# A change to a kernel

A Trainium2 kernel in Tile for eight cores. Each change is traced through the code before it is run; then its result is given, and at the end why.

## The inputs

From the reference program:

~~~python
D_MODEL = 1024
BATCH = 1
SEQ = 1024
DEPTH = 1
CHUNK = 64
Q_BLOCK = 128
SPARSE_Q_BLOCK = 64
D_MIX = D_MODEL
A_HEADS = 4
A_QK_DIM = 64
A_V_DIM = 2 * A_QK_DIM
A_WIDTH = A_HEADS * A_V_DIM
A_QK_WIDTH = A_HEADS * 2 * A_QK_DIM
B_HEADS = 8
B_HEAD_DIM = 64
B_WIDTH = B_HEADS * B_HEAD_DIM
IDX_HEADS = 4
IDX_DIM = 64
TOPK_MAX = 256
N_BUCKETS = 32
MAX_DISTANCE = 128
N_BIAS_HEADS = A_HEADS + B_HEADS
EPS = 1e-6
SPLIT_SIZES = (A_QK_WIDTH, A_QK_WIDTH, A_WIDTH, A_WIDTH,
               B_WIDTH, B_WIDTH, B_WIDTH, B_WIDTH,
               IDX_HEADS * IDX_DIM, IDX_DIM, IDX_HEADS)
D_IN_PROJ = sum(SPLIT_SIZES)
kernel_name = "hybrid_diffattn_dsa_streaming_block"
_drawn_inputs = setup_float32
def setup_float32(seed: int = 0) -> dict:
    key = jax.random.key(0)
    ks = jax.random.split(key, 12)
    f32 = jnp.float32
    x = jax.random.normal(ks[0], (BATCH, SEQ, D_MODEL), f32)
    norm_w = 1.0 + 0.01 * jax.random.normal(ks[1], (DEPTH, D_MODEL), f32)
    w_in = jax.random.normal(ks[2], (DEPTH, D_MODEL, D_IN_PROJ), f32) * D_MODEL ** -0.5
    w_out = jax.random.normal(ks[3], (DEPTH, D_MIX, D_MODEL), f32) * D_MIX ** -0.5
    lambda_q1 = 0.1 * jax.random.normal(ks[4], (DEPTH, A_QK_DIM), f32)
    lambda_k1 = 0.1 * jax.random.normal(ks[5], (DEPTH, A_QK_DIM), f32)
    lambda_q2 = 0.1 * jax.random.normal(ks[6], (DEPTH, A_QK_DIM), f32)
    lambda_k2 = 0.1 * jax.random.normal(ks[7], (DEPTH, A_QK_DIM), f32)
    subln_w = 1.0 + 0.01 * jax.random.normal(ks[8], (DEPTH, A_V_DIM), f32)
    rel_bias = 0.5 * jax.random.normal(ks[9], (N_BUCKETS, N_BIAS_HEADS), f32)
    final_norm_w = 1.0 + 0.01 * jax.random.normal(ks[10], (D_MODEL,), f32)
    return {"x": x, "norm_w": norm_w, "w_in": w_in, "w_out": w_out,
            "lambda_q1": lambda_q1, "lambda_k1": lambda_k1,
            "lambda_q2": lambda_q2, "lambda_k2": lambda_k2,
            "subln_w": subln_w, "rel_bias": rel_bias, "final_norm_w": final_norm_w}
def setup_float32(seed=0):
    import zlib
    import numpy as np
    out = dict(_drawn_inputs(seed))
    spreads = {}
    factors = {'norm_w': 6.452,
     'lambda_k1': 5.597,
     'lambda_q2': 5.953,
     'subln_w': 8.0,
     'final_norm_w': 5.843}
    for name, (base, spread) in spreads.items():
        noise = np.random.default_rng([zlib.crc32(name.encode()), seed]).standard_normal(out[name].shape)
        drawn = base * np.exp(spread * noise) if base else spread * noise
        out[name] = __import__('jax').numpy.asarray(drawn.astype(out[name].dtype))
    for name, factor in factors.items():
        out[name] = (out[name] * factor).astype(out[name].dtype)
    return out
def setup_inputs():
    return {k: jnp.asarray(v).astype(jnp.bfloat16) for k, v in setup_float32(0).items()}
~~~

## The kernel

This version passes the check below.

~~~python
from contextlib import ExitStack
import numpy as np
import ml_dtypes
import concourse.bass as bass
from concourse import mybir
from concourse.libnrt import PhysicalAddress
from concourse.replica_groups import get_dma_mask_from_physical, logical_to_physical_core_id
F32 = mybir.dt.float32
F16 = mybir.dt.float16
BF = mybir.dt.bfloat16
ACT = mybir.ActivationFunctionType
ALU = mybir.AluOpType
AX = mybir.AxisListType
GROUPS = [list(range(8))]
BUCKET_STEPS = [(-90, 14), (-63, 13), (-45, 12), (-31, 11), (-22, 10), (-15, 9), (-11, 8), (-7, 7), (-6, 6),
                (-5, 5), (-4, 4), (-3, 3), (-2, 2), (-1, 1), (0, 0), (1, 17), (2, 18), (3, 19), (4, 20), (5, 21),
                (6, 22), (7, 23), (8, 24), (12, 25), (16, 26), (23, 27), (32, 28), (46, 29), (64, 30), (91, 31)]
NEG = -60000.0
OFF = dict(aq=0, ak=512, av=1024, ag=1536, bq=2048, bk=2560, bv=3072, bg=3584, idx=4096)
ROUNDS = 7
SHR = 2.0 ** -40
TIE = 1e-30
def input_shard_spec():
    return {}
def _bucket_onehot():
    rel = np.arange(-255, 129)
    b = np.full(rel.shape, 15)
    for start, v in BUCKET_STEPS:
        b[rel >= start] = v
    e = np.zeros((32, rel.size), np.float32)
    e[b, np.arange(rel.size)] += 1.0
    e[15, :] -= 1.0
    return e.astype(ml_dtypes.bfloat16)
def _row_table():
    R = ROUNDS
    ulp = 2.0 ** -16
    steps = [65540]
    for _ in range(R):
        steps.append(-(-steps[-1] // 3))
    steps = steps[1:] + steps[-1:]
    tab = np.zeros((8, 128, 8 + 4 * R), np.float32)
    for c in range(8):
        for p in range(128):
            ext = c * 128 + 64 + (64 if p >= 64 else 0)
            if ext > 256:
                f = 256.0 / ext
                a, b = 1.01 * np.sqrt(f / (1 - f)), 1.01 * np.sqrt((1 - f) / f)
            else:
                a, b = 17.0, 0.5
            tab[c, p, 0:7] = (ext, -1.0 / ext, -(1 + 2e-6) / ext, 1.0 / (a + b), a / (a + b),
                              steps[0] * ulp + ulp / 4, 2 * steps[0] * ulp + ulp / 4)
    for r in range(R):
        tab[:, :, 8 + 4 * r:10 + 4 * r] = steps[r] * ulp
        for j in range(2):
            tab[:, :, 10 + 4 * r + j] = (j + 1) * (steps[r + 1] - steps[r]) * ulp
    return tab
def kernel(tc, ins, outs):
    nc = tc.nc
    V, S, G, T, D = nc.vector, nc.scalar, nc.gpsimd, nc.tensor, nc.sync
    x, w_in, w_out = ins["x"], ins["w_in"], ins["w_out"]
    out = outs[0]
    eye = np.eye(128, dtype=np.float32)
    c_idh = nc.inline_tensor(np.concatenate([eye, eye[::-1]], 1).astype(np.float16), "c_idh")
    c_oneh = nc.inline_tensor(_bucket_onehot(), "c_oneh")
    c_row = nc.inline_tensor(_row_table(), "c_row")
    c_iota = nc.inline_tensor(np.broadcast_to(np.arange(1024, dtype=np.float16), (128, 1024)).copy(), "c_iota")
    bias_dram = nc.dram_tensor("bias_scratch", [12, 384], F16)
    pid_s = nc.sync.partition_id()
    pid_t = nc.tensor.partition_id()
    wv = w_in[0].rearrange("(k p) e -> p k e", p=128)
    with tc.sbuf_pool(name="per", bufs=1) as per, tc.sbuf_pool(name="wk", bufs=2) as wk, \
            tc.sbuf_pool(name="sm", bufs=4) as sm:
        early = ExitStack()
        ps = early.enter_context(tc.psum_pool(name="ps", bufs=2))
        pt = early.enter_context(tc.psum_pool(name="pt", bufs=2))
        po = early.enter_context(tc.psum_pool(name="po", bufs=2))
        def P(shape, dt, name, tag=None):
            return per.tile(shape, dt, name=name, tag=tag or name)
        xown = P([128, 1024], BF, "xown")
        D.dma_start(out=xown[:], in_=x[0][bass.ds(pid_s * 128, 128), :])
        nwb = P([128, 1024], BF, "nwb", "g_nwb")
        D.dma_start(out=nwb[:], in_=ins["norm_w"][0].partition_broadcast(128))
        idhx = P([128, 256], F16, "idhx")
        D.dma_start(out=idhx[:], in_=c_idh[:, :])
        idh, exh = idhx[:, 0:128], idhx[:, 128:256]
        widx = P([128, 8, 324], BF, "widx", "g_widx")
        D.dma_start(out=widx[:, :, 256:324], in_=wv[:, :, 4352:4420])
        D.dma_start(out=widx[:, :, 0:256], in_=wv[:, :, 4096:4352])
        rowt = P([128, 8 + 4 * ROUNDS], F32, "rowt")
        D.dma_start(out=rowt[:], in_=c_row[bass.ds(pid_s, 1), :, :].rearrange("o p f -> (o p) f"))
        iota = P([128, 1024], F16, "iota")
        D.dma_start(out=iota[:], in_=c_iota[:, :])
        oneh = P([32, 384], BF, "oneh")
        D.dma_start(out=oneh[:], in_=c_oneh[:, :])
        relb = P([32, 12], BF, "relb")
        D.dma_start(out=relb[:], in_=ins["rel_bias"][:, :])
        wkq = P([128, 8, 256], BF, "wkq")
        for dst, off in ((0, OFF["bk"]), (64, OFF["ak"]), (128, OFF["bq"]), (192, OFF["aq"])):
            D.dma_start(out=wkq[:, :, dst:dst + 64], in_=wv[:, :, bass.ds(pid_s * 64 + off, 64)])
        mhalf = P([128, 8], F32, "mhalf")
        G.memset(mhalf[:], -0.5)
        kAll = P([128, 8, 1024], F16, "kAll", "g_kAll")
        qAll = P([128, 8, 128], F16, "qAll")
        QB = P([128, 4, 128], F16, "QB")
        V.memset(kAll[64:128], 0.0)
        V.memset(qAll[64:128], 0.0)
        V.memset(QB[64:128], 0.0)
        pb = po.tile([128, 512], F32, name="o")
        T.matmul(pb[0:12, 0:384], lhsT=relb[:], rhs=oneh[:], start=True, stop=True)
        bsb = P([12, 384], F16, "bsb")
        S.copy(out=bsb[:], in_=pb[0:12, 0:384])
        D.dma_start(out=bias_dram[:, :], in_=bsb[:])
        junk = wk.tile([128, 1024], BF, name="junk")
        r_ = P([128, 1], F32, "r_")
        S.activation(out=junk[:], in_=xown[:], func=ACT.Square, accum_out=r_[:])
        V.tensor_scalar(out=r_[:], in0=r_[:], scalar1=1.0 / 1024, scalar2=1e-6, op0=ALU.mult, op1=ALU.add)
        G.tensor_tensor(out=r_[:], in0=r_[:], in1=mhalf[:, 0:1], op=ALU.pow)
        h32 = P([128, 1024], F32, "h32", "g_h32")
        hhi = P([128, 1024], F16, "hhi", "g_hhi")
        hlo = P([128, 1024], F16, "hlo", "g_hlo")
        hT = P([128, 8, 128], F16, "hT")
        lT = P([128, 8, 128], F16, "lT", "g_lT")
        tph = pt.tile([128, 8, 128], F16, name="tp", tag="t")
        tpl = pt.tile([128, 8, 128], F16, name="tp", tag="t")
        for n in range(2):
            sl = slice(n * 512, (n + 1) * 512)
            V.scalar_tensor_tensor(out=h32[:, sl], in0=xown[:, sl], scalar=r_[:], in1=nwb[:, sl], op0=ALU.mult, op1=ALU.mult)
            S.copy(out=hhi[:, sl], in_=h32[:, sl])
            for k in range(n * 4, n * 4 + 4):
                T.transpose(tph[:, k, :], hhi[:, k * 128:(k + 1) * 128], idh)
            V.tensor_tensor(out=hlo[:, sl], in0=h32[:, sl], in1=hhi[:, sl], op=ALU.subtract)
            V.tensor_copy(out=hT[:, n * 4:n * 4 + 4, :], in_=tph[:, n * 4:n * 4 + 4, :])
            for k in range(n * 4, n * 4 + 4):
                T.transpose(tpl[:, k, :], hlo[:, k * 128:(k + 1) * 128], idh)
            S.copy(out=lT[:, n * 4:n * 4 + 4, :], in_=tpl[:, n * 4:n * 4 + 4, :])
        kp = po.tile([128, 512], F32, name="o")
        for g, src in enumerate((hT, lT)):
            for k in range(8):
                T.matmul(kp[:, 0:68], lhsT=src[:, k, :], rhs=widx[:, k, 256:324], start=(g == 0 and k == 0), stop=(g == 1 and k == 7))
        khl = P([128, 128], F16, "khl")
        iw = P([128, 4], F32, "iw")
        S.copy(out=khl[:, 0:64], in_=kp[:, 0:64])
        V.tensor_tensor(out=khl[:, 64:128], in0=kp[:, 0:64], in1=khl[:, 0:64], op=ALU.subtract)
        V.tensor_copy(out=iw[:], in_=kp[:, 64:68])
        tpk = pt.tile([128, 8, 128], F16, name="tp", tag="t")
        T.transpose(tpk[:, 0, :], khl[:], idh)
        kidx = P([128, 128], F16, "kidx")
        V.tensor_copy(out=kidx[:], in_=tpk[:, 0, :])
        KA3 = P([128, 8, 128], F16, "KA")
        KA = KA3[:].rearrange("p r f -> p (r f)")
        hA, hB = P([128, 8, 512], F16, "hA"), P([128, 8, 512], F16, "hB")
        with tc.collective(replica_groups=GROUPS, shared_outs=[KA3[:], hA[:], hB[:]], sems=3) as cc:
            ra, rb, rc = cc.sems
            ib = cc.remote_dma_broadcast_einops(hA[:], hT[:, 0:4, :].rearrange("p k q -> p (k q)"), remote_sem=rb, repeat="R p f -> S p R f")
            ia = cc.remote_dma_broadcast_einops(KA3[:], kidx[:], remote_sem=ra, repeat="R p f -> S p R f")
            ic = cc.remote_dma_broadcast_einops(hB[:], hT[:, 4:8, :].rearrange("p k q -> p (k q)"), remote_sem=rc, repeat="R p f -> S p R f")
            cc.wait_inc(rb, ib, acquire=[hA[:]])
            cc.wait_inc(ra, ia, acquire=[KA3[:]])
            cc.wait_inc(rc, ic, acquire=[hB[:]])
        hv = [t_[:].rearrange("p r (k q) -> p r k q", k=4) for t_ in (hA, hB)]
        wo = P([128, 8, 1024], BF, "wo")
        wvg = P([128, 8, 320], BF, "wvg")
        G.tensor_copy(out=wvg[:, 0, 0:1], in_=hB[:, 0, 0:1])
        for dst, n, off in ((0, 128, (pid_s // 2) * 128 + OFF["av"]), (128, 64, pid_s * 64 + OFF["bv"]),
                            (192, 64, pid_s * 64 + OFF["ag"]), (256, 64, pid_s * 64 + OFF["bg"])):
            D.dma_start(out=wvg[:, :, dst:dst + n], in_=wv[:, :, bass.ds(off, n)])
        hank = P([128, 256], F16, "hank")
        src = bias_dram[bass.ds(pid_s // 2, 1), :]
        D.dma_start(out=hank[:], in_=bass.AP(src.tensor, src.offset, [[1, 128], [1, 256]]))
        G.memset(hank[64:128, 192:256], NEG)
        bd = bias_dram[:, :]
        hankB = P([128, 8, 256], F16, "hankB")
        D.dma_start(out=hankB[:], in_=bass.AP(bd.tensor, 4 * 384, [[1, 128], [384, 8], [1, 256]]))
        lamt = P([128, 4, 64], BF, "lamt")
        subw = P([128, 128], BF, "subw")
        fnw = P([128, 1024], BF, "fnw")
        G.tensor_copy(out=subw[:, 0:1], in_=hB[:, 0, 0:1])
        G.tensor_copy(out=fnw[:, 0:1], in_=hB[:, 0, 0:1])
        G.tensor_copy(out=wo[:, 0, 0:1], in_=hB[:, 0, 0:1])
        D.dma_start(out=subw[:], in_=ins["subln_w"][0].partition_broadcast(128))
        D.dma_start(out=wo[:], in_=w_out[0].rearrange("(k p) e -> p k e", p=128))
        D.dma_start(out=fnw[:], in_=ins["final_norm_w"][:].partition_broadcast(128))
        qp = po.tile([128, 512], F32, name="o")
        for g, src in enumerate((hT, lT)):
            for k in range(8):
                T.matmul(qp[:, 0:256], lhsT=src[:, k, :], rhs=widx[:, k, 0:256], start=(g == 0 and k == 0), stop=(g == 1 and k == 7))
        qd = P([128, 4, 128], F16, "qd")
        ql = P([128, 4, 64], F16, "ql")
        q3 = qp[:, 0:256].rearrange("p (h d) -> p h d", h=4)
        S.copy(out=qd[:, :, 0:64], in_=q3)
        S.copy(out=qd[:, :, 64:128], in_=q3)
        V.tensor_tensor(out=ql[:], in0=q3, in1=qd[:, :, 0:64], op=ALU.subtract)
        tpq = pt.tile([128, 8, 128], F16, name="tp", tag="t")
        for h in range(4):
            T.transpose(tpq[:, h, :], qd[:, h, :], idh)
            T.transpose(tpq[0:64, 4 + h, :], ql[:, h, :], idh)
        QA = P([128, 4, 128], F16, "QA")
        V.tensor_copy(out=QA[:], in_=tpq[:, 0:4, :])
        S.copy(out=QB[0:64], in_=tpq[0:64, 4:8, :])
        ext = P([128, 1], F32, "ext")
        V.scalar_tensor_tensor(out=ext[:], in0=khl[:, 0:1], scalar=0.0, in1=rowt[:, 0:1], op0=ALU.mult, op1=ALU.add)
        pen = P([128, 1024], F32, "pen")
        V.tensor_scalar(out=pen[:], in0=iota[:], scalar1=ext[:], scalar2=-1e30, op0=ALU.is_ge, op1=ALU.mult)
        alw = P([128, 1024], BF, "alw")
        V.tensor_scalar(out=alw[:], in0=iota[:], scalar1=ext[:], scalar2=None, op0=ALU.is_lt)
        kk = P([128, 3], F32, "kk")
        G.memset(kk[:, 0:1], 768.0)
        G.memset(kk[:, 1:2], 512.0)
        G.memset(kk[:, 2:3], 768.0)
        E_ = mybir.EngineType
        main = ExitStack()
        main.enter_context(tc.manual_schedule(engines={E_.PE, E_.DVE, E_.Activation}))
        sc = P([128, 1024], F32, "sc", "g_sc")
        eq = P([128, 1024], F16, "eq", "g_hhi")
        s1, s2 = P([128, 2], F32, "s1"), P([128, 2], F32, "s2")
        qT, kT = P([128, 1024], F16, "qT"), P([128, 1024], F16, "kT")
        lps, pks = [], []
        def score_mm(g):
            n, h = g // 4, g % 4
            sl = slice(n * 512, (n + 1) * 512)
            lp = po.tile([128, 512], F32, name="o") if h % 2 else pt.tile([128, 512], F32, name="tp", tag="t")
            T.matmul(lp[:], lhsT=QA[:, h, :], rhs=KA[:, sl], start=True, stop=False)
            T.matmul(lp[:], lhsT=QB[:, h, :], rhs=KA[:, sl], start=False, stop=True)
            lps.append(lp)
        def score_acc(g):
            n, h = g // 4, g % 4
            sl = slice(n * 512, (n + 1) * 512)
            rl = wk.tile([128, 512], F32, name="rl", bufs=3)
            S.activation(out=rl[:], in_=lps[g][:], func=ACT.Relu)
            V.scalar_tensor_tensor(out=sc[:, sl], in0=rl[:], scalar=iw[:, h:h + 1], in1=(sc if h else pen)[:, sl], op0=ALU.mult, op1=ALU.add)
        def score_stats(n):
            sl = slice(n * 512, (n + 1) * 512)
            scm = wk.tile([128, 512], F32, name="rl", bufs=3)
            V.scalar_tensor_tensor(out=scm[:], in0=sc[:, sl], scalar=1.0, in1=alw[:, sl], op0=ALU.mult, op1=ALU.mult, accum_out=s1[:, n:n + 1])
            junk = wk.tile([128, 1024], BF, name="junk")
            S.activation(out=junk[:, 0:512], in_=scm[:], func=ACT.Square, accum_out=s2[:, n:n + 1])
            (V if n else G).tensor_scalar(out=eq[:, sl], in0=sc[:, sl], scalar1=0.0, scalar2=None, op0=ALU.is_equal)
        def kq_mm(i):
            if i % 16 == 0:
                pks.append(ps.tile([128, 1024], F32, name="s"))
            n, k, c0 = i % 16 // 8, i % 8, i // 16 * 128
            T.matmul(pks[-1][:, n * 512:(n + 1) * 512], lhsT=wkq[:, k, c0:c0 + 128], rhs=hv[k // 4][:, n * 4:n * 4 + 4, k % 4, :], start=(k == 0), stop=(k == 7))
        for g in range(8):
            score_mm(g)
            if g >= 3:
                kq_mm(2 * (g - 3))
                kq_mm(2 * (g - 3) + 1)
            score_acc(g)
            if g % 4 == 3:
                score_stats(g // 4)
        for i in range(10, 32):
            kq_mm(i)
        S.copy(out=kT[:], in_=pks[0][:])
        with tc.collective(replica_groups=GROUPS, shared_outs=[kAll[0:64]], sems=1) as cc:
            (ra,) = cc.sems
            ia = cc.remote_dma_broadcast_einops(kAll[0:64], kT[0:64, :], remote_sem=ra, repeat="R p f -> S p R f")
            cc.wait_inc(ra, ia, acquire=[kAll[0:64]])
        mu, ve, isd, off = (P([128, 1], F32, n_) for n_ in ("mu", "ve", "isd", "off"))
        cj = P([128, 1024], F16, "cj")
        zr = P([128, 1024], F16, "zr", "g_hlo")
        low = P([128, 1024], F32, "low", "g_h32")
        scp = P([128, 1024], F32, "scp")
        u = P([128, 1024], F16, "u")
        cc2, bb, tp_, tq = (P([128, 2], F32, n_) for n_ in ("cc2", "bb", "tp_", "tq"))
        nb = P([128, 1], F32, "nb")
        def scan(q):
            sl = slice(q * 256, (q + 1) * 256)
            V.tensor_tensor_scan(out=zr[:, sl], data0=eq[:, sl], data1=eq[:, sl], initial=zr[:, q * 256 - 1:q * 256] if q else 0.0,
                                 op0=ALU.add, op1=ALU.bypass)
        V.tensor_scalar(out=mu[:], in0=s1[:, 0:1], scalar1=s1[:, 1:2], scalar2=rowt[:, 1:2], op0=ALU.add, op1=ALU.mult)
        V.tensor_scalar(out=ve[:], in0=s2[:, 0:1], scalar1=s2[:, 1:2], scalar2=rowt[:, 2:3], op0=ALU.add, op1=ALU.mult)
        V.scalar_tensor_tensor(out=ve[:], in0=mu[:], scalar=mu[:], in1=ve[:], op0=ALU.mult, op1=ALU.add)
        V.tensor_scalar(out=ve[:], in0=ve[:], scalar1=-1.0, scalar2=1e-30, op0=ALU.mult, op1=ALU.max)
        G.tensor_tensor(out=isd[:], in0=ve[:], in1=mhalf[:, 0:1], op=ALU.pow)
        G.tensor_scalar(out=scp[:], in0=sc[:], scalar1=SHR, scalar2=0.0, op0=ALU.mult, op1=ALU.add)
        scan(0)
        V.tensor_scalar(out=isd[:], in0=isd[:], scalar1=rowt[:, 3:4], scalar2=None, op0=ALU.mult)
        V.scalar_tensor_tensor(out=off[:], in0=mu[:], scalar=isd[:], in1=rowt[:, 4:5], op0=ALU.mult, op1=ALU.add)
        scan(1)
        S.activation(out=u[:], in_=sc[:], func=ACT.Relu, scale=isd[:], bias=off[:])
        S.activation(out=qT[:], in_=pks[1][:], func=ACT.Copy, scale=0.125)
        with tc.collective(replica_groups=GROUPS, shared_outs=[qAll[0:64]], sems=1) as cc:
            (rb,) = cc.sems
            ib = cc.remote_dma_broadcast_einops(qAll[0:64], qT[0:64, :].rearrange("p (s f) -> p s f", s=8), remote_sem=rb, rearrange="R p S f -> S p R f")
            cc.wait_inc(rb, ib, acquire=[qAll[0:64]])
        early.close()
        late = ExitStack()
        ps = late.enter_context(tc.psum_pool(name="ps2", bufs=3))
        pt = late.enter_context(tc.psum_pool(name="pt2", bufs=2))
        tcs = [rowt[:, 5:7]]
        def probe(r, on_act):
            a = tcs[-1]
            V.tensor_scalar(out=cj[:], in0=u[:], scalar1=a[:, 0:1], scalar2=None, op0=ALU.is_lt, op1=ALU.add, accum_out=cc2[:, 0:1])
            if on_act:
                jk = wk.tile([128, 1024], BF, name="junk")
                S.activation(out=jk[:], in_=u[:], func=ACT.Sign, bias=a[:, 1:2], scale=-1.0, accum_out=cc2[:, 1:2])
            else:
                V.tensor_scalar(out=cj[:], in0=u[:], scalar1=a[:, 1:2], scalar2=None, op0=ALU.is_lt, op1=ALU.add, accum_out=cc2[:, 1:2])
            V.tensor_tensor(out=tp_[:], in0=a, in1=rowt[:, 10 + 4 * r:12 + 4 * r], op=ALU.add)
        def step(r, on_act):
            V.scalar_tensor_tensor(out=bb[:], in0=cc2[:], scalar=1.0, in1=kk[:, 0:2] if on_act else kk[:, 0:3:2], op0=ALU.mult, op1=ALU.is_le, accum_out=nb[:])
            V.scalar_tensor_tensor(out=tq[:], in0=rowt[:, 8 + 4 * r:10 + 4 * r], scalar=nb[:], in1=tp_[:], op0=ALU.mult, op1=ALU.add)
            tcs.append(tq[:])
        chi, need, nd, ex, thr = (P([128, 1], F32, n_) for n_ in ("chi", "need", "nd", "ex", "thr"))
        m8, sel8 = P([128, 8], F32, "m8"), P([128, 8], F32, "sel8")
        msk = P([128, 1024], BF, "msk")
        def tie_break():
            G.tensor_scalar(out=low[:], in0=zr[:], scalar1=-TIE, scalar2=0.0, op0=ALU.mult, op1=ALU.add)
            G.tensor_tensor(out=scp[:], in0=scp[:], in1=low[:], op=ALU.add)
        def last_keys():
            jk = wk.tile([128, 1024], BF, name="junk")
            S.activation(out=jk[:], in_=u[:], func=ACT.Sign, bias=tq[:, 0:1], scale=-1.0, accum_out=chi[:])
            V.scalar_tensor_tensor(out=low[:], in0=u[:], scalar=tq[:, 0:1], in1=scp[:], op0=ALU.is_ge, op1=ALU.subtract, reverse1=True)
            V.max(out=m8[:], in_=low[:])
            V.tensor_scalar(out=need[:], in0=chi[:], scalar1=0.5, scalar2=-257.0, op0=ALU.mult, op1=ALU.add)
            V.tensor_scalar(out=nd[:], in0=need[:], scalar1=7.0, scalar2=0.0, op0=ALU.min, op1=ALU.max)
            V.tensor_tensor(out=ex[:], in0=nd[:], in1=need[:], op=ALU.subtract)
            V.scalar_tensor_tensor(out=sel8[:], in0=iota[:, 0:8], scalar=nd[:], in1=m8[:], op0=ALU.is_equal, op1=ALU.mult, accum_out=thr[:])
            V.tensor_scalar(out=ex[:], in0=ex[:], scalar1=TIE, scalar2=None, op0=ALU.mult)
            V.tensor_scalar(out=thr[:], in0=thr[:], scalar1=ex[:], scalar2=-1e17, op0=ALU.add, op1=ALU.max)
            for n in range(2):
                sl = slice(n * 512, (n + 1) * 512)
                V.tensor_scalar(out=msk[:, sl], in0=scp[:, sl], scalar1=thr[:], scalar2=NEG, op0=ALU.is_lt, op1=ALU.mult)
        vv = P([128, 8, 128], F16, "vv")
        vB = P([128, 8, 64], F16, "vB")
        sendA = P([128, 8, 256], F16, "sendA")
        pvs, ths = [None] * 4, [None] * 4
        def v_mm(w):
            pvs[w] = ps.tile([128, 1024], F32, name="s")
            for i in range(2):
                for k in range(8):
                    T.matmul(pvs[w][:, i * 512:i * 512 + 320], lhsT=hv[k // 4][:, 2 * w + i, k % 4, :], rhs=wvg[:, k, :], start=(k == 0), stop=(k == 7))
        def v_out(w):
            p3 = pvs[w][:].rearrange("p (a f) -> p a f", a=2)
            tt = slice(2 * w, 2 * w + 2)
            ths[w] = sm.tile([128, 2, 128], F16, name="th")
            S.copy(out=vv[:, tt, :], in_=p3[:, :, 0:128])
            S.copy(out=vB[:, tt, :], in_=p3[:, :, 128:192])
            S.activation(out=ths[w][:], in_=p3[:, :, 192:320], func=ACT.Tanh, scale=0.5)
        def v_gate(w):
            p3 = pvs[w][:].rearrange("p (a f) -> p a f", a=2)
            V.scalar_tensor_tensor(out=sendA[:, 2 * w:2 * w + 2, 128:256], in0=ths[w][:], scalar=1.0, in1=p3[:, :, 192:320], op0=ALU.add, op1=ALU.mult)
        asp, anm, asu, apr, atp, apT, aop = ([None] * 8 for _ in range(7))
        def a_s(i):
            w = (i + 1) * 128
            sp = asp[i] = ps.tile([128, 1024], F32, name="s")
            b0 = max(0, (i - 1) * 128)
            for c0 in range(0, w, 512):
                c1 = min(w, c0 + 512)
                a0, a1 = max(b0, c0), min(w, c1)
                T.matmul(sp[:, c0:c1], lhsT=qT[64:128, i * 128:(i + 1) * 128], rhs=kT[64:128, c0:c1], start=True, stop=a1 <= a0)
                if a1 > a0:
                    h0 = a0 - (i - 1) * 128
                    T.matmul(sp[:, a0:a1], lhsT=exh, rhs=hank[:, h0:h0 + a1 - a0], start=False, stop=True)
        def a_n(i):
            anm[i] = sm.tile([128, 1], F32, name="nm")
            V.tensor_reduce(out=anm[i][:], in_=asp[i][:, 0:(i + 1) * 128], axis=AX.X, op=ALU.max, negate=True)
        def a_e(i):
            apr[i] = wk.tile([128, 1024], F16, name="pr")
            asu[i] = sm.tile([128, 1], F32, name="su")
            S.activation(out=apr[i][:, 0:(i + 1) * 128], in_=asp[i][:, 0:(i + 1) * 128], func=ACT.Exp, bias=anm[i][:], accum_out=asu[i][:])
        def a_t(i):
            atp[i] = pt.tile([128, 8, 128], F16, name="tp", tag="t")
            for j in range(i + 1):
                T.transpose(atp[i][:, j, :], apr[i][:, j * 128:(j + 1) * 128], idh)
        def a_c(i):
            apT[i] = wk.tile([128, 8, 128], F16, name="pT")
            S.copy(out=apT[i][:, 0:i + 1, :], in_=atp[i][:, 0:i + 1, :])
        def a_v(i):
            aop[i] = pt.tile([128, 512], F32, name="op", tag="t")
            for j in range(i + 1):
                T.matmul(aop[i][:, 0:128], lhsT=apT[i][:, j, :], rhs=vv[:, j, :], start=(j == 0), stop=(j == i))
        def a_o(i):
            rs = sm.tile([128, 1], F32, name="rs")
            V.reciprocal(out=rs[:], in_=asu[i][:])
            V.tensor_scalar(out=sendA[:, i, 0:128], in0=aop[i][:, 0:128], scalar1=rs[:], scalar2=None, op0=ALU.mult)
        vAll = P([128, 8, 512], F16, "vAll")
        lpr, lsum, lexp, nlam = P([128, 2, 64], F32, "lpr"), P([128, 2], F32, "lsum"), P([128, 2], F32, "lexp"), P([128, 1], F32, "nlam")
        v_mm(0)
        a_s(0)
        a_s(1)
        probe(0, True)
        scan(2)
        step(0, True)
        v_out(0)
        v_mm(1)
        probe(1, True)
        scan(3)
        tie_break()
        step(1, True)
        a_n(0)
        a_n(1)
        a_e(0)
        a_e(1)
        a_t(0)
        a_s(2)
        probe(2, True)
        v_gate(0)
        step(2, True)
        v_out(1)
        a_c(0)
        a_t(1)
        a_v(0)
        a_s(3)
        v_mm(2)
        probe(3, True)
        a_n(2)
        step(3, True)
        a_c(1)
        a_e(2)
        a_o(0)
        a_v(1)
        a_t(2)
        probe(4, False)
        a_n(3)
        a_o(1)
        v_gate(1)
        step(4, False)
        a_c(2)
        a_e(3)
        v_out(2)
        a_v(2)
        a_t(3)
        a_s(4)
        v_mm(3)
        probe(5, False)
        v_gate(2)
        a_n(4)
        step(5, False)
        a_c(3)
        a_e(4)
        v_out(3)
        a_v(3)
        a_t(4)
        a_s(5)
        with tc.collective(replica_groups=GROUPS, shared_outs=[vAll[:]], sems=1) as cc:
            (ra,) = cc.sems
            ia = cc.remote_dma_broadcast_einops(vAll[:], vB[:].rearrange("p t f -> p (t f)"), remote_sem=ra, repeat="R p f -> S p R f")
            cc.wait_inc(ra, ia, acquire=[vAll[:]])
        probe(6, False)
        a_o(2)
        a_n(5)
        step(6, False)
        a_s(6)
        a_c(4)
        a_e(5)
        a_v(4)
        a_t(5)
        v_gate(3)
        a_o(3)
        last_keys()
        G.tensor_copy(out=lamt[:, :, 0:1], in_=tq[:, 0:1].unsqueeze(2).to_broadcast([128, 4, 1]))
        for i, nme in enumerate(("lambda_q1", "lambda_k1", "lambda_q2", "lambda_k2")):
            D.dma_start(out=lamt[:, i, :], in_=ins[nme][0].partition_broadcast(128))
        G.tensor_tensor(out=lpr[:], in0=lamt[:, 0::2, :], in1=lamt[:, 1::2, :], op=ALU.mult)
        sw = P([128, 128], F32, "sw")
        G.tensor_scalar(out=sw[:], in0=subw[:], scalar1=0.4, scalar2=0.0, op0=ALU.mult, op1=ALU.add)
        a_n(6)
        a_e(6)
        a_c(5)
        a_v(5)
        a_s(7)
        a_o(4)
        a_n(7)
        a_e(7)
        a_t(6)
        a_c(6)
        a_v(6)
        a_o(5)
        a_t(7)
        a_c(7)
        a_v(7)
        V.tensor_reduce(out=lsum[:], in_=lpr[:], axis=AX.X, op=ALU.add)
        S.activation(out=lexp[:], in_=lsum[:], func=ACT.Exp)
        V.tensor_scalar(out=nlam[:], in0=lexp[:, 1:2], scalar1=lexp[:, 0:1], scalar2=-0.2, op0=ALU.subtract, op1=ALU.add)
        mixA, mixB = P([128, 4, 128], F16, "mixA"), P([128, 8, 64], F16, "mixB")
        mT = P([128, 8, 128], F16, "mT")
        ad, asq = P([128, 4, 128], F32, "ad", "g_lT"), P([128, 4, 128], F32, "asq", "g_nwb")
        ams, gs = P([128, 4], F32, "ams"), P([128, 4, 128], F32, "gs", "g_hhi")
        sps, nms, sus, rss, prs, tps, pTs, ops = ([None] * 8 for _ in range(8))
        yps = []
        def b_scores(h):
            sp = sps[h] = ps.tile([128, 1024], F32, name="s")
            for n in range(2):
                T.matmul(sp[:, n * 512:(n + 1) * 512], lhsT=qAll[:, h, :], rhs=kAll[:, h, n * 512:(n + 1) * 512], start=True, stop=False)
            for w_ in range(2):
                T.matmul(sp[:, bass.ds(((pid_t + 7 + w_) % 8) * 128, 128)], lhsT=exh, rhs=hankB[:, h, w_ * 128:(w_ + 1) * 128], start=False, stop=False)
        def b_mask(h):
            for n in range(2):
                T.matmul(sps[h][:, n * 512:(n + 1) * 512], lhsT=idh, rhs=msk[:, n * 512:(n + 1) * 512], start=False, stop=True)
        def b_max(h):
            nms[h] = sm.tile([128, 1], F32, name="nm")
            V.tensor_reduce(out=nms[h][:], in_=sps[h][:], axis=AX.X, op=ALU.max, negate=True)
        def b_exp(h):
            prs[h] = wk.tile([128, 1024], F16, name="pr")
            sus[h] = sm.tile([128, 1], F32, name="su")
            S.activation(out=prs[h][:], in_=sps[h][:], func=ACT.Exp, bias=nms[h][:], accum_out=sus[h][:])
        def b_transpose(h):
            tps[h] = pt.tile([128, 8, 128], F16, name="tp", tag="t")
            for j in range(8):
                T.transpose(tps[h][:, j, :], prs[h][:, j * 128:(j + 1) * 128], idh)
        def b_copy(h):
            pTs[h] = wk.tile([128, 8, 128], F16, name="pT")
            (V.tensor_copy if h in (2, 5, 6, 7) else S.copy)(out=pTs[h][:], in_=tps[h][:])
        def b_values(h):
            ops[h] = pt.tile([128, 512], F32, name="op", tag="t")
            for j in range(8):
                T.matmul(ops[h][:, 0:64], lhsT=pTs[h][:, j, :], rhs=vAll[:, h, j * 64:(j + 1) * 64], start=(j == 0), stop=(j == 7))
        def b_out(h):
            rs = sm.tile([128, 1], F32, name="rs")
            V.reciprocal(out=rs[:], in_=sus[h][:])
            if h < 4:
                V.tensor_scalar(out=mixB[:, h, :], in0=ops[h][:, 0:64], scalar1=rs[:], scalar2=None, op0=ALU.mult)
            else:
                V.scalar_tensor_tensor(out=mixB[:, h, :], in0=ops[h][:, 0:64], scalar=rs[:], in1=recvA[:, h, 192:256], op0=ALU.mult, op1=ALU.mult)
        def project(n, k):
            for k_ in k:
                T.matmul(yps[0][:, n * 512:(n + 1) * 512], lhsT=mT[:, k_, :], rhs=wo[:, k_, n * 512:(n + 1) * 512], start=False, stop=(k_ == 7))
        def turn(src, k0, n):
            t_ = ps.tile([128, 8, 128], F16, name="s")
            for j in range(n):
                T.transpose(t_[:, j, :], src[:, j * 128:(j + 1) * 128], idh)
            return t_
        def turned(t_, k0, n, scale):
            S.activation(out=mT[:, k0:k0 + n, :], in_=t_[:, 0:n, :], func=ACT.Copy, scale=scale)
        mixBf = mixB[:].rearrange("p a b -> p (a b)")
        mixAf = mixA[:].rearrange("p a b -> p (a b)")
        def combine(step):
            if step == 1:
                V.tensor_reduce(out=ams[:], in_=asq[:], axis=AX.X, op=ALU.add)
                V.tensor_scalar(out=ams[:], in0=ams[:], scalar1=1.0 / 128, scalar2=1e-6, op0=ALU.mult, op1=ALU.add)
                G.tensor_tensor(out=ams[:], in0=ams[:], in1=mhalf[:, 0:4], op=ALU.pow)
                G.tensor_tensor(out=gs[:], in0=gs[:], in1=ad[:], op=ALU.mult)
            if step == 3:
                V.tensor_tensor(out=mixA[:], in0=gs[:], in1=ams[:].unsqueeze(2).to_broadcast([128, 4, 128]), op=ALU.mult)
        yss = P([128, 2], F32, "yss")
        z = P([128, 1024], F32, "z", "g_sc")
        yo = P([128, 1024], BF, "yo", "g_hlo")
        ynr = P([128, 1], F32, "ynr")
        for h in range(3):
            b_scores(h)
        a_o(6)
        a_o(7)
        recvA = P([128, 8, 256], F16, "recvA", "g_widx")
        with tc.collective(replica_groups=GROUPS, shared_outs=[recvA[:]], sems=1) as cc:
            (ra,) = cc.sems
            ia = cc.remote_dma_broadcast_einops(recvA[:], sendA[:], remote_sem=ra, rearrange="R p S f -> S p R f")
            cc.wait_inc(ra, ia, acquire=[recvA[:]])
        G.tensor_scalar(out=ad[:], in0=recvA[:, 1::2, 0:128], scalar1=nlam[:], scalar2=0.0, op0=ALU.mult, op1=ALU.add)
        G.tensor_tensor(out=ad[:], in0=ad[:], in1=recvA[:, 0::2, 0:128], op=ALU.add)
        G.tensor_tensor(out=asq[:], in0=ad[:], in1=ad[:], op=ALU.mult)
        for a in range(4):
            G.tensor_tensor(out=gs[:, a, :].rearrange("p (a b) -> p a b", a=2), in0=recvA[:, 2 * a:2 * a + 2, 128:192],
                            in1=sw[:].rearrange("p (a b) -> p a b", a=2), op=ALU.mult)
        for h in range(3):
            b_mask(h)
            b_max(h)
            if h < 2:
                b_exp(h)
        b_transpose(0)
        for h in range(8):
            b_copy(h)
            if h + 2 < 8:
                b_exp(h + 2)
            if h + 3 < 8:
                b_scores(h + 3)
                b_mask(h + 3)
                b_max(h + 3)
            if h == 5:
                yps.append(ps.tile([128, 1024], F32, name="s"))
                for n in range(2):
                    T.matmul(yps[0][:, n * 512:(n + 1) * 512], lhsT=idh, rhs=xown[:, n * 512:(n + 1) * 512], start=True, stop=False)
            if h in (6, 7):
                project(h - 6, range(0, 4))
            if h == 7:
                project(0, range(4, 6))
            b_values(h)
            b_out(h)
            if h + 1 < 8:
                b_transpose(h + 1)
            combine(h)
            if h == 4:
                V.tensor_tensor(out=mixB[:, 0:4, :], in0=mixB[:, 0:4, :], in1=recvA[:, 0:4, 192:256], op=ALU.mult)
            if h == 5:
                tA = turn(mixAf, 0, 4)
                turned(tA, 0, 4, 1.0)
            if h == 6:
                tB = turn(mixBf, 4, 2)
                turned(tB, 4, 2, 0.5)
        project(1, range(4, 6))
        tB = turn(mixBf[:, 256:512], 6, 2)
        turned(tB, 6, 2, 0.5)
        for n in range(2):
            project(n, range(6, 8))
        yp = yps[0]
        for n in range(2):
            sl = slice(n * 512, (n + 1) * 512)
            junk = wk.tile([128, 1024], BF, name="junk")
            S.activation(out=junk[:, 0:512], in_=yp[:, sl], func=ACT.Square, accum_out=yss[:, n:n + 1])
            V.tensor_tensor(out=z[:, sl], in0=yp[:, sl], in1=fnw[:, sl], op=ALU.mult)
        V.tensor_scalar(out=ynr[:], in0=yss[:, 0:1], scalar1=yss[:, 1:2], scalar2=1.0 / 1024, op0=ALU.add, op1=ALU.mult)
        V.tensor_scalar(out=ynr[:], in0=ynr[:], scalar1=1e-6, scalar2=None, op0=ALU.add)
        G.tensor_tensor(out=ynr[:], in0=ynr[:], in1=mhalf[:, 0:1], op=ALU.pow)
        S.activation(out=yo[:, 512:1024], in_=z[:, 512:1024], func=ACT.Copy, scale=ynr[:])
        V.tensor_scalar(out=yo[:, 0:512], in0=z[:, 0:512], scalar1=ynr[:], scalar2=None, op0=ALU.mult)
        main.close()
        late.close()
        fin = P([128, 8, 1024], BF, "fin", "g_kAll")
        with tc.collective(replica_groups=GROUPS, shared_outs=[fin[:]], sems=2) as cc:
            ra, rb = cc.sems
            for arm in tc.SwitchCoreId([mybir.EngineType.Pool, mybir.EngineType.SP]):
                rank = arm.logical % 8
                node = arm.pa.node_id
                cores = [logical_to_physical_core_id(arm.logical - rank + r, node) for r in range(8)]
                masks = [get_dma_mask_from_physical(cores[r], cores[0]) for r in range(8)]
                near = [r for r in range(1, 8) if masks[r].bit_count() == 16]
                far = [r for r in range(1, 8) if r not in near]
                if rank:
                    root = PhysicalAddress.from_phys(cores[0], node_id=node)
                    cc.remote_dma(fin[:, rank, :], yo[:], remote_sem=ra if rank in near else rb, pid=root.pnc, routing_id=root.rid, dma_engine_mask=masks[rank])
                    continue
                cc.wait_entry_barrier(synchronizes=[fin[:]])
                D.dma_start(out=out[0, 0:128, :], in_=yo[:])
                for sem, ranks in ((ra, near), (rb, far)):
                    if ranks:
                        cc.wait_inc(sem, sum(masks[r].bit_count() for r in ranks), acquire=[fin[:, r, :] for r in ranks])
                    for r in ranks:
                        D.dma_start(out=out[0, r * 128:(r + 1) * 128, :], in_=fin[:, r, :])
~~~

## The check

Each version is built for the chip and then run in the instruction-level simulator with its race detector on. The run must end, and the outputs must be finite and agree with the reference within bounds. A version can fail by a data race, a semaphore race, a deadlock, NaN or inf, wrong values, a read of memory that it has not written, or a refusal by the build. The simulator fills memory that was never written with NaN and refuses most reads of bytes that still belong to an earlier tile. Tile gives a tile its slot at its first write; tiles of one tag take their slots in the order in which the code first writes them, while other ready work may be reordered; a deadlock over slots is found when the kernel is built.

## Change 1, to the kernel above

~~~diff
--- before.py
+++ after.py
@@ -70,10 +70,9 @@
     wv = w_in[0].rearrange("(k p) e -> p k e", p=128)
     with tc.sbuf_pool(name="per", bufs=1) as per, tc.sbuf_pool(name="wk", bufs=2) as wk, \
             tc.sbuf_pool(name="sm", bufs=4) as sm:
-        early = ExitStack()
-        ps = early.enter_context(tc.psum_pool(name="ps", bufs=2))
-        pt = early.enter_context(tc.psum_pool(name="pt", bufs=2))
-        po = early.enter_context(tc.psum_pool(name="po", bufs=2))
+        late = ExitStack()
+        ps = late.enter_context(tc.psum_pool(name="ps", bufs=3))
+        pt = late.enter_context(tc.psum_pool(name="pt", bufs=2))
         def P(shape, dt, name, tag=None):
             return per.tile(shape, dt, name=name, tag=tag or name)
         xown = P([128, 1024], BF, "xown")
@@ -102,10 +101,9 @@
         kAll = P([128, 8, 1024], F16, "kAll", "g_kAll")
         qAll = P([128, 8, 128], F16, "qAll")
         QB = P([128, 4, 128], F16, "QB")
-        V.memset(kAll[64:128], 0.0)
         V.memset(qAll[64:128], 0.0)
         V.memset(QB[64:128], 0.0)
-        pb = po.tile([128, 512], F32, name="o")
+        pb = ps.tile([128, 512], F32, name="s")
         T.matmul(pb[0:12, 0:384], lhsT=relb[:], rhs=oneh[:], start=True, stop=True)
         bsb = P([12, 384], F16, "bsb")
         S.copy(out=bsb[:], in_=pb[0:12, 0:384])
@@ -115,6 +113,8 @@
         S.activation(out=junk[:], in_=xown[:], func=ACT.Square, accum_out=r_[:])
         V.tensor_scalar(out=r_[:], in0=r_[:], scalar1=1.0 / 1024, scalar2=1e-6, op0=ALU.mult, op1=ALU.add)
         G.tensor_tensor(out=r_[:], in0=r_[:], in1=mhalf[:, 0:1], op=ALU.pow)
+        for j in range(8):
+            G.memset(kAll[64:128, j, :], 0.0)
         h32 = P([128, 1024], F32, "h32", "g_h32")
         hhi = P([128, 1024], F16, "hhi", "g_hhi")
         hlo = P([128, 1024], F16, "hlo", "g_hlo")
@@ -133,7 +133,7 @@
             for k in range(n * 4, n * 4 + 4):
                 T.transpose(tpl[:, k, :], hlo[:, k * 128:(k + 1) * 128], idh)
             S.copy(out=lT[:, n * 4:n * 4 + 4, :], in_=tpl[:, n * 4:n * 4 + 4, :])
-        kp = po.tile([128, 512], F32, name="o")
+        kp = ps.tile([128, 512], F32, name="s")
         for g, src in enumerate((hT, lT)):
             for k in range(8):
                 T.matmul(kp[:, 0:68], lhsT=src[:, k, :], rhs=widx[:, k, 256:324], start=(g == 0 and k == 0), stop=(g == 1 and k == 7))
@@ -170,6 +170,7 @@
         G.memset(hank[64:128, 192:256], NEG)
         bd = bias_dram[:, :]
         hankB = P([128, 8, 256], F16, "hankB")
+        G.tensor_copy(out=hankB[:, 0, 0:1], in_=hB[:, 0, 0:1])
         D.dma_start(out=hankB[:], in_=bass.AP(bd.tensor, 4 * 384, [[1, 128], [384, 8], [1, 256]]))
         lamt = P([128, 4, 64], BF, "lamt")
         subw = P([128, 128], BF, "subw")
@@ -180,7 +181,7 @@
         D.dma_start(out=subw[:], in_=ins["subln_w"][0].partition_broadcast(128))
         D.dma_start(out=wo[:], in_=w_out[0].rearrange("(k p) e -> p k e", p=128))
         D.dma_start(out=fnw[:], in_=ins["final_norm_w"][:].partition_broadcast(128))
-        qp = po.tile([128, 512], F32, name="o")
+        qp = ps.tile([128, 512], F32, name="s")
         for g, src in enumerate((hT, lT)):
             for k in range(8):
                 T.matmul(qp[:, 0:256], lhsT=src[:, k, :], rhs=widx[:, k, 0:256], start=(g == 0 and k == 0), stop=(g == 1 and k == 7))
@@ -218,7 +219,7 @@
         def score_mm(g):
             n, h = g // 4, g % 4
             sl = slice(n * 512, (n + 1) * 512)
-            lp = po.tile([128, 512], F32, name="o") if h % 2 else pt.tile([128, 512], F32, name="tp", tag="t")
+            lp = ps.tile([128, 512], F32, name="s") if g in (1, 3, 5) else pt.tile([128, 512], F32, name="tp", tag="t")
             T.matmul(lp[:], lhsT=QA[:, h, :], rhs=KA[:, sl], start=True, stop=False)
             T.matmul(lp[:], lhsT=QB[:, h, :], rhs=KA[:, sl], start=False, stop=True)
             lps.append(lp)
@@ -283,10 +284,6 @@
             (rb,) = cc.sems
             ib = cc.remote_dma_broadcast_einops(qAll[0:64], qT[0:64, :].rearrange("p (s f) -> p s f", s=8), remote_sem=rb, rearrange="R p S f -> S p R f")
             cc.wait_inc(rb, ib, acquire=[qAll[0:64]])
-        early.close()
-        late = ExitStack()
-        ps = late.enter_context(tc.psum_pool(name="ps2", bufs=3))
-        pt = late.enter_context(tc.psum_pool(name="pt2", bufs=2))
         tcs = [rowt[:, 5:7]]
         def probe(r, on_act):
             a = tcs[-1]
@@ -377,77 +374,82 @@
         vAll = P([128, 8, 512], F16, "vAll")
         lpr, lsum, lexp, nlam = P([128, 2, 64], F32, "lpr"), P([128, 2], F32, "lsum"), P([128, 2], F32, "lexp"), P([128, 1], F32, "nlam")
         v_mm(0)
-        a_s(0)
-        a_s(1)
         probe(0, True)
         scan(2)
         step(0, True)
-        v_out(0)
+        a_s(0)
+        a_s(1)
         v_mm(1)
         probe(1, True)
         scan(3)
         tie_break()
         step(1, True)
+        v_out(0)
+        probe(2, True)
         a_n(0)
         a_n(1)
+        step(2, True)
         a_e(0)
         a_e(1)
         a_t(0)
+        a_t(1)
         a_s(2)
-        probe(2, True)
-        v_gate(0)
-        step(2, True)
+        a_s(3)
         v_out(1)
-        a_c(0)
-        a_t(1)
-        a_v(0)
-        a_s(3)
         v_mm(2)
         probe(3, True)
+        v_gate(0)
+        step(3, True)
+        a_c(0)
+        a_c(1)
+        a_v(0)
+        a_v(1)
         a_n(2)
-        step(3, True)
-        a_c(1)
+        a_n(3)
         a_e(2)
+        a_e(3)
         a_o(0)
-        a_v(1)
+        a_o(1)
         a_t(2)
-        probe(4, False)
-        a_n(3)
-        a_o(1)
-        v_gate(1)
-        step(4, False)
-        a_c(2)
-        a_e(3)
-        v_out(2)
-        a_v(2)
         a_t(3)
         a_s(4)
         v_mm(3)
+        probe(4, False)
+        v_gate(1)
+        step(4, False)
+        v_out(2)
+        a_c(2)
+        a_c(3)
+        a_v(2)
+        a_v(3)
+        a_s(5)
         probe(5, False)
+        a_n(4)
         v_gate(2)
-        a_n(4)
         step(5, False)
-        a_c(3)
         a_e(4)
         v_out(3)
-        a_v(3)
-        a_t(4)
-        a_s(5)
         with tc.collective(replica_groups=GROUPS, shared_outs=[vAll[:]], sems=1) as cc:
             (ra,) = cc.sems
             ia = cc.remote_dma_broadcast_einops(vAll[:], vB[:].rearrange("p t f -> p (t f)"), remote_sem=ra, repeat="R p f -> S p R f")
             cc.wait_inc(ra, ia, acquire=[vAll[:]])
+        a_n(5)
+        a_e(5)
+        a_o(2)
+        a_o(3)
+        a_t(4)
+        a_s(6)
+        a_t(5)
+        a_s(7)
+        a_c(4)
+        a_c(5)
+        a_v(4)
+        a_v(5)
         probe(6, False)
-        a_o(2)
-        a_n(5)
+        a_n(6)
         step(6, False)
-        a_s(6)
-        a_c(4)
-        a_e(5)
-        a_v(4)
-        a_t(5)
         v_gate(3)
-        a_o(3)
+        a_e(6)
         last_keys()
         G.tensor_copy(out=lamt[:, :, 0:1], in_=tq[:, 0:1].unsqueeze(2).to_broadcast([128, 4, 1]))
         for i, nme in enumerate(("lambda_q1", "lambda_k1", "lambda_q2", "lambda_k2")):
@@ -455,19 +457,14 @@
         G.tensor_tensor(out=lpr[:], in0=lamt[:, 0::2, :], in1=lamt[:, 1::2, :], op=ALU.mult)
         sw = P([128, 128], F32, "sw")
         G.tensor_scalar(out=sw[:], in0=subw[:], scalar1=0.4, scalar2=0.0, op0=ALU.mult, op1=ALU.add)
-        a_n(6)
-        a_e(6)
-        a_c(5)
-        a_v(5)
-        a_s(7)
+        a_n(7)
         a_o(4)
-        a_n(7)
+        a_o(5)
         a_e(7)
         a_t(6)
         a_c(6)
+        a_t(7)
         a_v(6)
-        a_o(5)
-        a_t(7)
         a_c(7)
         a_v(7)
         V.tensor_reduce(out=lsum[:], in_=lpr[:], axis=AX.X, op=ALU.add)
~~~

### Trace

1. The hunks, in order.
   - Hunk 1: pools `early` (`ps` 2, `pt` 2, `po` 2) give way to one `late` stack, `ps` with 3 slots and `pt` with 2.
   - Hunk 2: `V.memset(kAll[64:128])` goes; `pb` moves to `ps` tag `s`.
   - Hunk 3: eight `G.memset(kAll[64:128, j, :], 0.0)` are added.
   - Hunks 4 and 6: `kp` and `qp` move to tag `s`.
   - Hunk 5: a one-column `G.tensor_copy` into `hankB` precedes its DMA.
   - Hunk 7: `lp` uses tag `s` for g = 1, 3, 5, otherwise tag `t`.
   - Hunk 8: `early.close()` and the second pair of pools go.
   - Hunks 9 and 10: the interleaving of `v_*`, `a_*`, `probe`, `step` and the `vAll` collective is reordered.

2. PSUM space. Tag `s` is sized to its largest tile, [128,1024] F32, 4 KiB or two banks; three slots take 6 banks. Tag `t` holds [128,8,128] F16 or [128,512] F32, 2 KiB each; two slots take 2 banks. The total is 8 of 8. `late.close()` still stands at the end and nothing names `po` any more. Closed.

3. `kAll`. Does every byte of rows 64–127 still get zero before `b_scores` reads `kAll[:, h, ...]`? j = 0 to 7 cover columns j·1024 to (j+1)·1024, together all 8192. The target is SBUF, legal for GpSimd. The collective writes only `kAll[0:64]`, so remote data and zeros do not overlap. The later matmul is a tracked read-after-write. Closed.

4. `hankB`. The copy reads `hB[:, 0, 0:1]`, which `cc.wait_inc(rc, ic, acquire=[hB[:]])` has acquired; both sides are F16 in SBUF. The DMA then overwrites all of `hankB`, a tracked write-after-write, so the real bias remains. `wvg`, queued earlier, is gated by the same `hB`, and nothing needed to send `hB` comes after these DMAs. The first collective needs `hT`, whose inputs load earlier. Closed.

5. Early slots, tag `s`, in order of first write: `pb`, `kp`, `qp`, lp1, lp3, pks0, lp5, pks1. `pb` is freed by the `bsb` copy, `kp` by `khl` and `iw`, `qp` by `qd` and `ql`; none waits for a later `s` tile. lp1 and lp3 are freed by their Relu in `score_acc`. When lp5 is written, pks0 is live and lp3's Relu needs only matmul 3. pks1 comes at i = 16, after lp5's matmul, with pks0 live. Tag `t` sees g = 0, 2, 4, 6, 7: g = 7 waits for Relu 4, which precedes it. Closed.

6. Does the accumulate state survive smaller tiles in a two-bank slot? Each bank's first matmul still has `start=True`: `pks` per n, `v_mm` per i, `a_s` per c0. The Trainium skill (PSUM page) says that flag clears the written-bits of the whole 2 KiB bank over the quadrants written and overwrites its own output, so an old `lp` leaves no sum behind. The bias matmul in `a_s` adds inside a chunk just written. Closed.

7. The new order per engine, since PE, DVE and Activation are under `manual_schedule`.
   - PE: v0 s0 s1 v1 t0 t1 s2 s3 v2 av0 av1 t2 t3 s4 v3 av2 av3 s5 t4 s6 t5 s7 av4 av5 t6 t7 av6 av7.
   - ACT: sign0 sign1 vo0 sign2 e0 e1 vo1 sign3 c0 c1 e2 e3 vo2 c2 c3 e4 vo3 e5 c4 c5 e6 sign(last) e7 c6 c7.
   - DVE: p0 st0 p1 st1 p2 n0 n1 st2 p3 vg0 st3 n2 n3 o0 o1 p4 vg1 st4 p5 n4 vg2 st5 n5 o2 o3 p6 n6 st6 vg3 last n7 o4 o5.

8. Do three `s` slots cycle without a circle? v0, s0, s1 fill them; pks0 and pks1 go free by the kT and qT copies. v1 stalls until e0, which needs n0 and sign2; neither needs v1. Live: v0 s1 v1. s2 takes s1's slot after e1. s3 needs vg0, which follows p3 and needs vo0, both independent of s3. Live: v1 s2 s3.
   The tight spot is v2. vg1 cannot free v1 in time, because on DVE it follows o0, and o0 needs av0, behind v2 on PE. The slot must come from e2. e2 follows sign3, c0, c1 on ACT; t0 and t1 are already done, vo1 needs only v1, and n2 follows st3, which needs sign3. So e2 runs and frees s2.

9. Continuing: s4 takes s3's slot after e3. v3 waits for vg1: DVE passes o0 and o1 once av0 and av1 ran, both ahead of v3 on PE. s5 takes v2's slot (vg2) or s4's (e4); n4 needs s4. s6 takes the other. s7 takes s5's after e5, which needs vo3 (v3 done) and n5 (s5 done). `b_scores(0..2)` then need vg3, e6, e7. n6 and n7 need s6 and s7, written before. No cycle.

10. Two `t` slots: t0, t1, then av0 and av1 wait for c0 and c1; t2 and t3 wait for o0 and o1; av2 and av3 for c2 and c3; t4 and t5 for o2 and o3; av4 and av5 for c4 and c5; t6 and t7 for o4 and o5; av6 and av7 for c6 and c7. Is o0 behind anything that needs t2? Before it on DVE stand n2 and n3, needing s2 and s3, already issued. Is c6 behind e7? Yes, and e7 needs n7 and s7, not t7. o4 stands behind `last_keys`, whose inputs are probes and `scp`. `b_transpose(0)` waits for o6, which needs av6. Closed.

11. SBUF slots. `pr` has 2: e2 and e3 follow t0 and t1; e4 and e5 need t2 and t3, ahead of t4 on PE; e6 needs t4, e7 needs t5. `pT` has 2: c2 needs av0, c4 needs av2, c6 needs av4. `su` has 4: e4 needs o0, e7 needs o3, both earlier on DVE without needing e4 or e7. `th` has 4 for four tiles.

12. Values. av0 and av1 read `vv[:, 0:2]` from vo0; av2 and av3 need vo1, av4 and av5 vo2, av6 and av7 vo3; all are written earlier in the code. Each `probe(r)` follows `step(r-1)`, so `tcs[-1]` is right; `last_keys` follows `step(6)`. `tie_break` follows `scan(3)`, so `zr` is complete. `vAll` is sent after `v_out(3)`. `sendA` is sent after `a_o(7)` and `v_gate(3)`. `msk` is set before `b_mask`. Closed.

13. Bank conflicts: the PSUM page forbids two engines in one bank × quadrant at once. `a_n` precedes `a_e` through `anm`, `v_out` precedes `v_gate` through `ths`, and any slot reuse waits for the earlier tile's accessors. No unordered pair appears.

14. Weighing. No fault was found. The riskiest access is v2's write into a slot while v1, s2 and s3 are live; `a_e(2)` frees s2, and nothing ahead of it on ACT or DVE waits for v2. What remains uncertain is the builder's own handling of these stalls, though v1's stall was already of that form. The forecast is a pass.

Verdict before the run: it passes the check (chance of passing: 86 in 100).

### Result

The version passed the check.

## Why change 1 passed

A near version deadlocked:

~~~text
concourse.bass_interp.DeadlockException: Deadlock detected!
Tile tp_670 (needed by I-671, InstMatmult from kernel.py::362) is waiting for a slot of tag 't' of pool 'pt' (bufs=2); all of that tag's slots are held by op_633, op_637.
If the tiles on a line above must be live at the same time, raise bufs= for their tag or give some of them another tag.
Core 0, ins I-672, InstMatmult from kernel.py::362 deadlocked waiting for instruction I-671, InstMatmult from kernel.py::362 to start in instruction I-672
Core 0, ins I-673, InstMatmult from kernel.py::362 deadlocked waiting for instruction I-672, InstMatmult from kernel.py::362 to start in instruction I-673
[cut]
~~~

From that version to this one:

~~~diff
--- before.py
+++ after.py
@@ -409,10 +409,10 @@
         a_e(2)
         a_e(3)
+        a_o(0)
+        a_o(1)
         a_t(2)
         a_t(3)
         a_s(4)
         v_mm(3)
-        a_o(0)
-        a_o(1)
         probe(4, False)
         v_gate(1)
@@ -436,4 +436,6 @@
         a_n(5)
         a_e(5)
+        a_o(2)
+        a_o(3)
         a_t(4)
         a_s(6)
@@ -446,10 +448,7 @@
         probe(6, False)
         a_n(6)
-        a_o(2)
-        a_o(3)
         step(6, False)
         v_gate(3)
         a_e(6)
-        a_t(6)
         last_keys()
         G.tensor_copy(out=lamt[:, :, 0:1], in_=tq[:, 0:1].unsqueeze(2).to_broadcast([128, 4, 1]))
@@ -460,10 +459,11 @@
         G.tensor_scalar(out=sw[:], in0=subw[:], scalar1=0.4, scalar2=0.0, op0=ALU.mult, op1=ALU.add)
         a_n(7)
-        a_e(7)
-        a_c(6)
         a_o(4)
         a_o(5)
+        a_e(7)
+        a_t(6)
+        a_c(6)
+        a_t(7)
         a_v(6)
-        a_t(7)
         a_c(7)
         a_v(7)
~~~

The tightest spot is the wait of `a_t(4)` on the two `t` slots. `a_v(2)` and `a_v(3)` hold both until `a_o(2)` and `a_o(3)` read them. PE must then issue t4, s6, t5, s7 in that order.

In the near version `a_o(2)` and `a_o(3)` stood after `a_n(6)`. DVE reaches o2 only after n6, n6 reads the scores of s6, and PE reaches s6 only after t4, which waits for o2: a circle.

The message fits by its numbers. `op_633` and `op_637` lie four apart, one tile and three matmuls, which is `a_v(2)` followed by `a_v(3)`. `tp_670` is therefore likely the tile of `a_t(4)`, with I-671 its first transpose.

In the passing version `a_o(2)` and `a_o(3)` follow `a_e(5)`, before `a_t(4)`. On DVE only n5 stands just ahead, and n5 needs s5, which PE issues before t4. o2 and o3 need av2 and av3, also earlier on PE, so the slots come free.

The deciding rule comes from the code (`pt`, bufs=2, PE and DVE in written order under `manual_schedule`) and the message, which names slots held by live tiles.

On a chip. No chip run of this version is shown, and a pass in the simulator leaves that open.

The trace in hindsight. Steps 7 and 10 decided it: step 7 gives DVE as "n5 o2 o3 p6 n6", and step 10 sees that t4 and t5 wait for o2 and o3. Step 10 walks out o0 against t2, c6 behind e7 and o4 behind `last_keys`, but leaves the o2, n6, s6, t4 chain untested, so the near version's circle was not named.

Step 5 is false where it says "lp3's Relu needs only matmul 3": the Relu writes `rl` with bufs=3, and g = 3 is the fourth such tile, so it also needs DVE's accumulate of g = 0. That accumulate does not wait for a PSUM slot of lp5, so the conclusion stands.

The result settles step 14's doubt about how the builder handles these stalls in this build and simulation.

To carry over. When work on a two-slot PSUM tag is reordered under a manual schedule, check for each waiting tile that the reader freeing its slot is not queued behind an instruction that needs work the producing engine issues after the wait.
